# A change to a kernel

A Trainium2 kernel in Tile. Each change is traced through the code before it is run; then its result is given, and at the end why.

## The inputs

From the reference program:

~~~python
D_MODEL = 1024
BATCH = 1
SEQ = 128
DEPTH = 1
DEC_BATCH = 1
DEC_SEQ = 512
PAST_LEN = 128
GRID_W = 64
HA = 4
DKA = 128
DVA = 128
WA = HA * DVA
HB = 8
NB = 64
WB = HB * NB
R_DECAY = 64
R_AAA = 64
R_GATE = 128
RWKV_COLS = 3 * WB + 2 * R_DECAY + 2 * R_AAA + R_GATE
HC = 4
DHC = 128
WC = HC * DHC
D_FF = 2816
HGRN_CHUNK = 32
MLSTM_CHUNK = 64
RMS_EPS = 1e-6
RWKV_LN_EPS = 64e-5
IN_WIDTHS = (HA * DKA, HA * DKA, HA * DKA, WA, WA, RWKV_COLS, WC, WC, WC, WC, 4 * HC, 3 * D_MODEL)
D_IN = 3 * HA * DKA + 2 * WA + RWKV_COLS + 4 * WC + 4 * HC + 3 * D_MODEL
F32 = jnp.float32
kernel_name = 'hybrid_bidir_recurrent_diffusion_step'
~~~

The reference program's inputs, by name, type and shape:

~~~text
x_prompt: float32 [1, 128, 1024]
x_sample: float32 [1, 512, 1024]
state_hgrn: float32 [1, 1, 2, 4, 128, 128]
state_rwkv: float32 [1, 1, 2, 8, 64, 64]
state_mlstm_C: float32 [1, 1, 2, 4, 128, 128]
state_mlstm_n: float32 [1, 1, 2, 4, 128]
state_mlstm_m: float32 [1, 1, 2, 4]
c: float32 [1, 1024]
c_ctx: float32 [1024]
w_ada: float32 [1, 1024, 6144]
b_ada: float32 [1, 6144]
norms: float32 [1, 4, 1024]
w_in: float32 [1, 1024, 9616]
hgrn_lb: float32 [1, 512]
hgrn_norm: float32 [1, 512]
rwkv_mu: float32 [1, 4, 1920]
rwkv_w0: float32 [1, 2, 512]
rwkv_w2: float32 [1, 2, 64, 512]
rwkv_a0: float32 [1, 2, 512]
rwkv_a2: float32 [1, 2, 64, 512]
rwkv_g2: float32 [1, 128, 512]
rwkv_kk: float32 [1, 512]
rwkv_ka: float32 [1, 512]
rwkv_rk: float32 [1, 512]
rwkv_ln: float32 [1, 2, 512]
mlstm_gate_b: float32 [1, 4, 4]
mlstm_norm: float32 [1, 512]
w_branch: float32 [1, 3, 512, 1024]
w_out: float32 [1, 1024, 1024]
w_ffn_in: float32 [1, 1024, 5632]
w_ffn_out: float32 [1, 2816, 1024]
~~~

## The kernel

This version passes the check below. Parts that the changes do not touch are left out, as marked.

~~~python
from contextlib import ExitStack
import numpy as np
import concourse.bass as bass
import concourse.tile as tile
# ... lines 5 to 11 stand in the diff
T, TL, HN = 640, 512, 320
NE = 1
KD = 8
C_DECAY = float(np.exp(-0.5))
LN2 = float(np.log(2.0))
HQ, HFF, HFB, HI, HG, RW = 0, 512, 1024, 1536, 2048, 2560
MQ, MK, MV, MO, MG, GT = 4480, 4992, 5504, 6016, 6528, 6544
# ... lines 19 to 21 left out
def _mix(name, start):
    MIX_AT[name] = len(MIX)
    MIX.append(start)
# ... lines 25 to 39 left out
PC = {}
_np = 0
for _n, _w in (("b_ada", 48), ("norms", 32), ("mu", 60), ("w0", 8), ("a0", 8), ("kk", 4), ("ka", 4), ("rk", 4),
               ("ln", 8), ("lb", 4), ("hn", 4), ("mn", 4), ("gb", 1), ("m0", 1)):
    PC[_n] = _np
    _np += _w
NPC = _np
# ... lines 47 to 53 stand in the diff
COL_EPS6, COL_EPS64, COL_9LN2, COL_24LN2 = 0, 1, 2, 3
NMK = 12 * 64 + 7 * 128
def _consts():
    c = np.zeros((128, NCC), np.float32)
    p = np.arange(128)[:, None]
    j = np.arange(128)[None, :]
    def put(n, a):
        c[:, CC[n]:CC[n] + a.shape[1]] = a
    put("ident", (p == j) * 1.0)
    put("bones", (p // 64 == j // 64) * 1.0)
    put("bmean", (p // 64 == j // 64) / 64.0)
    s, t = p % 64, np.arange(64)[None, :]
    put("strict", (s < t) * 1.0)
    put("incl", (s <= t) * 1.0)
    put("strict_b", (s > t) * 1.0)
# ... lines 69 to 83 stand in the diff
            same = (s // (2 * b)) == (t // (2 * b))
            lower = same & ((s // b) % 2 == 1) & ((t // b) % 2 == 0)
            upper = same & ((s // b) % 2 == 0) & ((t // b) % 2 == 1)
            use = (upper if d == 0 else lower) if l == 0 else (lower if d == 0 else upper)
            m[:, (d * 6 + l) * 64:(d * 6 + l + 1) * 64] = use
    o = 12 * 64
# ... lines 90 to 96 stand in the diff
    for i, s in enumerate(starts):
        out[i] = w[:, s:s + width].reshape(K, 128, width).transpose(1, 0, 2)
    return out.reshape(len(starts), 128, K * width)
def _cols(a):
    return np.ascontiguousarray(a).reshape(-1, 128).T
def layout(i):
    g = {k: np.asarray(v) for k, v in i.items()}
    out = {}
    x = np.concatenate([g["x_sample"][0], g["x_prompt"][0]], axis=0)
    out["xT"] = x.T.reshape(KD, 128, T).transpose(1, 0, 2)
    out["cT"] = np.stack([g["c"][0], g["c_ctx"]], axis=1).reshape(KD, 128, 2).transpose(1, 0, 2)
# ... lines 108 to 110 left out
    mg = np.zeros((1024, 128), np.float32)
# ... lines 112 to 115 left out
    wv = np.zeros((8, 128, 4, 256), np.float32)
# ... lines 117 to 122 left out
    out["wbr"] = np.stack([g["w_branch"][0, b].reshape(4, 128, 4, 2, 128).transpose(2, 1, 3, 0, 4).reshape(4, 128, 1024)
                           for b in range(3)]).reshape(12, 128, 1024)
    out["wout"] = _blocks(g["w_out"][0], range(0, 1024, 128))
    st = []
    for j in range(22):
        st += [128 * j, 2816 + 128 * j]
    out["wff1"] = _blocks(g["w_ffn_in"][0], st)
    out["wff2"] = _blocks(g["w_ffn_out"][0], range(0, 1024, 128))
    pc = np.zeros((128, NPC), np.float32)
    def put(n, a):
        pc[:, PC[n]:PC[n] + a.shape[1]] = a
    put("b_ada", _cols(g["b_ada"]))
    put("norms", _cols(g["norms"]))
    put("mu", _cols(g["rwkv_mu"]))
    put("w0", _cols(g["rwkv_w0"]))
    put("a0", _cols(g["rwkv_a0"]))
    put("kk", _cols(g["rwkv_kk"]))
    put("ka", _cols(g["rwkv_ka"]))
    put("rk", _cols(g["rwkv_rk"]))
    put("ln", _cols(g["rwkv_ln"]))
    put("lb", _cols(g["hgrn_lb"]))
    put("hn", _cols(g["hgrn_norm"]))
    put("mn", _cols(g["mlstm_norm"]))
# ... lines 146 to 150 left out
    out["w2"] = g["rwkv_w2"][0].reshape(128, 512)
    out["a2"] = g["rwkv_a2"][0].reshape(128, 512)
    out["g2"] = g["rwkv_g2"][0]
    out["shg"] = g["state_hgrn"][0, 0].reshape(8, 128, 128).transpose(1, 0, 2)
    out["srw"] = g["state_rwkv"][0, 0].reshape(2, 4, 2, 64, 64).transpose(2, 4, 1, 0, 3).reshape(128, 4, 2, 64)
    cn = np.zeros((128, 8, 129), np.float32)
# ... lines 157 to 166 stand in the diff
    y = r["yT"].transpose(2, 1, 0).reshape(T, 1024)
    hg = r["ohg"].transpose(1, 0, 2).reshape(1, 1, 2, 4, 128, 128)
    rw = r["orw"].reshape(2, 64, 4, 2, 64).transpose(3, 2, 0, 4, 1).reshape(1, 1, 2, 8, 64, 64)
    cn = r["ocn"].transpose(1, 0, 2)
    c = cn[:, :, :128].reshape(1, 1, 2, 4, 128, 128)
    n = cn[:, :, 128].reshape(1, 1, 2, 4, 128)
# ... lines 173 to 184 stand in the diff
    def mul(out, a, b):
        tt(out, a, b, ALU.mult)
    def stt(out, a, s, b, op0, op1):
        dve.scalar_tensor_tensor(out, a, s, b, op0, op1)
    def ts(out, a, s1, s2=None, op0=ALU.mult, op1=ALU.add):
        if s2 is None:
# ... lines 191 to 197 left out
    with ExitStack() as top:
        cp = top.enter_context(tc.tile_pool(name="const", bufs=1))
        ps = top.enter_context(tc.tile_pool(name="ps", bufs=2, space=PSUM))
        raw_p = top.enter_context(tc.tile_pool(name="raw", bufs=3))
        ws_p = top.enter_context(tc.tile_pool(name="ws", bufs=3))
        hp = top.enter_context(tc.tile_pool(name="hp", bufs=1))
        cols = cp.tile([128, 8], F32, name="cols")
# ... lines 205 to 208 left out
        act.dma_start(cols, A["cst"][:, CC["cols"]:CC["cols"] + 8])
        def C(n, w=128):
            return cst[:, CC[n]:CC[n] + w]
        def col(i):
            return cols[:, i:i + 1]
# ... lines 214 to 219 left out
        def wsplit(src, n=1024):
            raw = wload(src, n)
            hi = ws_p.tile([128, 1024], F32R, name="whi")
            lo = ws_p.tile([128, 1024], F32R, name="wlo")
            act.copy(hi[:, :n], raw[:, :n])
            tt(lo[:, :n], raw[:, :n], f32(hi[:, :n]), ALU.subtract)
            return hi, lo
        def passes(w, x):
            return ((w[0], x[0]), (w[0], x[1]), (w[1], x[0]))
        def proj(wts, x, KB, evac):
            for n in range(2):
                acc = ps.tile([128, HN], F32, name="pj")
                i = 0
                for k in range(KB):
                    hi, lo, o = wts(k)
                    for a, b in passes((hi, lo), x):
                        mm(acc, a[:, o:o + 128], b[:, k, n * HN:(n + 1) * HN], i == 0, i == 3 * KB - 1)
# ... lines 237 to 244 stand in the diff
            def f(acc, n):
                act.activation(half(t, n), acc, AF.Copy, scale=scale)
            return f
        sc = cp.tile([128, KD, 2], F32, name="sc")
        act.activation(sc, cT, AF.Silu)
        mod = cp.tile([128, 48, 2], F32, name="mod")
        def ada(j):
# ... lines 252 to 256 left out
            tt(mod[:, j * 8:j * 8 + 8], acc, P("b_ada", j * 8, 8).unsqueeze(2).to_broadcast([128, 8, 2]), ALU.add)
        def modcols(i_norm, j_scale, name):
            a = cp.tile([128, KD, 2], F32, name=name)
            stt(a, mod[:, j_scale * 8:j_scale * 8 + 8], 1.0,
                P("norms", i_norm * 8, 8).unsqueeze(2).to_broadcast([128, KD, 2]), ALU.add, ALU.mult)
# ... lines 262 to 277 left out
        def modulate(xs, rstd, a, j_shift, pool_):
            hi = hp.tile([128, KD, T], F32R, name="h_hi")
            lo = hp.tile([128, KD, T], F32R, name="h_lo")
            for k in range(KD):
                t = pool_.tile([128, T], F32, name="mt", bufs=2)
                for s, e, c in RANGES:
                    stt(t[:, s:e], xs[k][:, s:e], a[:, k, c:c + 1], rstd[:, s:e], ALU.mult, ALU.mult)
                    b = mod[:, j_shift * 8 + k, c:c + 1]
                    act.activation(hi[:, k, s:e], t[:, s:e], AF.Identity, bias=b)
                    stt(lo[:, k, s:e], t[:, s:e], b, f32(hi[:, k, s:e]), ALU.add, ALU.subtract)
            return hi, lo
        with tc.tile_pool(name="st0", bufs=1) as s0:
# ... lines 290 to 308 stand in the diff
            with tc.tile_pool(name="ysp", bufs=1) as ysp, tc.tile_pool(name="gsig", bufs=2) as gsig_p:
                y = (ysp.tile([128, 4, T], F32R, name="y_hi"), ysp.tile([128, 4, T], F32R, name="y_lo"))
                for k in range(4):
                    act.copy(y[0][:, k], y32[:, k])
                    tt(y[1][:, k], y32[:, k], f32(y[0][:, k]), ALU.subtract)
                for mp in range(4):
                    hi, lo = wsplit(A["wbr"][b * 4 + mp])
                    for mi in range(2):
                        m = mp * 2 + mi
# ... lines 318 to 320 left out
                        mixproj(f"g{b}_{m}", h, ev_gate)
                        def ev(acc, n):
                            mh = half(merged[:, m], n)
                            if first:
                                stt(mh, half(gs, n), 1.0, acc, ALU.add, ALU.mult)
                            else:
# ... lines 327 to 333 stand in the diff
            rk_p = rs.enter_context(tc.tile_pool(name="rkv", bufs=2))
            tp = rs.enter_context(tc.tile_pool(name="rtmp", bufs=1))
            dp = rs.enter_context(tc.tile_pool(name="rdir", bufs=1))
            gp = rs.enter_context(tc.tile_pool(name="rgrp", bufs=2))
            w2 = lw.tile([128, 512], F32, name="w2")
            a2 = lw.tile([128, 512], F32, name="a2")
# ... lines 340 to 350 left out
            tt(cc[:, 1], P("mu", 0, 15), P("mu", 15, 15), ALU.add)
            tt(cc[:, 0], P("mu", 30, 15), P("mu", 45, 15), ALU.add)
            tt(cc[:, 0], cc[:, 0], cc[:, 1], ALU.add)
# ... lines 354 to 363 left out
            def shifted(name, j, out):
# ... lines 365 to 372 left out
                stt(o3[:, :, 1:], r3[:, :, :63], mu(0), o3[:, :, 1:], ALU.mult, ALU.add)
                stt(o3[:, :, :63], r3[:, :, 1:], mu(1), o3[:, :, :63], ALU.mult, ALU.add)
                c = TL + 64
                stt(out[:, c:c + 1], raw[:, c - 1:c], mu(0), out[:, c:c + 1], ALU.mult, ALU.add)
                stt(out[:, c - 1:c], raw[:, c:c + 1], mu(1), out[:, c - 1:c], ALU.mult, ALU.add)
                stt(out[:, 64:TL], raw[:, :TL - 64], mu(2), out[:, 64:TL], ALU.mult, ALU.add)
                stt(out[:, :TL - 64], raw[:, 64:TL], mu(3), out[:, :TL - 64], ALU.mult, ALU.add)
# ... lines 380 to 384 left out
            shifted("alo", 13, alo)
            shifted("glo", 14, glo)
            act.activation(glo, glo, AF.Tanh, scale=0.5)
            ts(glo, glo, 0.5, 0.5)
            dump("wlo", wlo)
            HS = ((0, 64), (64, 128))
# ... lines 391 to 396 stand in the diff
                    for dst, wt, lo_, i in ((tw, w2, wlo, d * 4 + p), (ta, a2, alo, 8 + d * 4 + p)):
                        acc = ps.tile([128, HN], F32, name="lr", tag="A")
                        mm(acc, wt[64 * d:64 * d + 64, p * 128:(p + 1) * 128], half(lo_[64 * d:64 * d + 64], n))
# ... lines 400 to 408 stand in the diff
                edge = 0 if d == 0 else 64
                last = 64 if d == 0 else 0
                pool.memset(Pe[:, :, edge:edge + 1], 1.0)
                act.activation(Pe[:, :, cur], v4(tw), AF.Exp, scale=-0.5 * C_DECAY)
                act.activation(tw, tw, AF.Exp, scale=0.5 * C_DECAY)
                iP = v4(tw)
                m1 = dp.tile([128, T], F32, name="m1")
                stt(m1, ta, 1.0, nkk, ALU.add, ALU.mult)
# ... lines 417 to 420 left out
                strict, incl = ("strict", "incl") if d == 0 else ("strict_b", "incl_b")
                def operands(c0, n):
# ... lines 423 to 428 left out
                    for e, (s0_, s1_) in enumerate(HS):
                        q0, q1 = HS[1 - e]
                        mul(AX[s0_:s1_, :n, e], v4(nkk)[s0_:s1_, cs], Pe[s0_:s1_, cs, prv])
                        stt(BK[s0_:s1_, :n, e], m1[s0_:s1_, cs], -0.5, iP[s0_:s1_, cs], ALU.mult, ALU.mult)
                        mul(BK[s0_:s1_, :n, 1 - e], m2[s0_:s1_, cs], iP[s0_:s1_, cs])
                        pool.tensor_copy(SV[q0:q1, :n, e], VT[q0:q1, cs])
# ... lines 435 to 441 stand in the diff
                        q0, q1 = HS[1 - e]
                        p1 = ps.tile([128, 4, 128], F32, name="p1", tag="A")
                        for i in range(n):
                            rhs = AX[s0_:s1_, i, 0:3:2] if e == 0 else AX[s0_:s1_, i, 1:3]
                            mm(p1[:, i], BK[s0_:s1_, i].rearrange("p a b -> p (a b)"), rhs)
                        def mk(nm, a, b):
                            return cst[a:b, CC[nm]:CC[nm] + 64].unsqueeze(1).to_broadcast([b - a, n, 64])
                        mul(Nt[s0_:s1_, :n], p1[s0_:s1_, :n, 0:64], mk(strict, s0_, s1_))
                        mul(AX[q0:q1, :n, e], p1[q0:q1, :n, 0:64], mk(strict, q0, q1))
                        mul(RR[:, e, :n], p1[:, :n, 64:128], mk(incl, 0, 128))
                    tr = ps.tile([128, 4, 128], F32, name="tr", tag="A")
                    BT = gp.tile([128, 4, 128], F32, name="BT")
# ... lines 454 to 459 stand in the diff
                        return msk[:, o:o + 64].unsqueeze(1).to_broadcast([128, n, 64])
                    Y = Es[0]
                    dve.copy_predicated(Y[:, :n], mki(0), Nt[:, :n])
                    Xt = gp.tile([128, 4, 64], F32, name="Xt")
                    dve.transpose(Xt[:, :n], Y[:, :n])
                    for l in range(1, 6):
# ... lines 466 to 472 left out
                            for s0_, s1_ in HS:
                                mm(y2[s0_:s1_, i], Es[l][s0_:s1_, i], Y[s0_:s1_, i])
                        Y = gp.tile([128, 4, 64], F32, name="Y")
                        act.copy(Y[:, :n], y2[:, :n])
                        if l < 5:
                            Xt = gp.tile([128, 4, 64], F32, name="Xt")
# ... lines 479 to 484 stand in the diff
                    for j, i in enumerate(order):
                        c = c0 + i
                        final = c == (9 if d == 0 else 8)
                        to = (SS, order[j + 1]) if j + 1 < n else nxt
                        z = ps.tile([128, 3, 64], F32, name="z", tag="D", bufs=1)
                        zs = gp.tile([128, 64], F32, name="zs")
# ... lines 491 to 497 left out
                        if final or to is not None:
# ... lines 499 to 502 left out
                            if final:
                                fs = gp.tile([128, 64], F32, name="fs", bufs=1)
                                stt(fs, z[:, 2], Pe[:, c, last:last + 1], sp_, ALU.mult, ALU.add)
                                sp.dma_start(A["orw"][:, p, d], fs)
                            else:
                                for e, (s0_, s1_) in enumerate(HS):
                                    stt(to[0][s0_:s1_, to[1], e], z[s0_:s1_, 2], Pe[s0_:s1_, c, last:last + 1],
                                        sp_[s0_:s1_], ALU.mult, ALU.add)
# ... lines 511 to 516 left out
                    else:
                        tt(dst, dst, oc[:, :n], ALU.add)
                done = []
                for gi, (c0, n) in enumerate(groups):
# ... lines 521 to 523 left out
                    for e, (s0_, s1_) in enumerate(HS):
                        if gi == 0:
                            sp.dma_start(SS[s0_:s1_, first, e], A["srw"][s0_:s1_, p, d])
                        elif gi == 2:
# ... lines 528 to 530 left out
                    done.append(g)
                    if gi:
                        scan(c0, n, g, None)
            def rwkv_pair(p):
                r = rk_p.tile([128, T], F32, name="r")
                k = rk_p.tile([128, T], F32, name="k")
                vx = rk_p.tile([128, T + 64], F32, name="v", bufs=1)
                v = vx[:, :T]
                shifted(f"r{p}", RB["r"] + p, r)
                shifted(f"k{p}", RB["k"] + p, k)
# ... lines 541 to 546 stand in the diff
                for n in range(2):
                    acc = ps.tile([128, HN], F32, name="kn", tag="A")
                    mm(acc, C("bones"), half(t1, n))
                    ts(half(nkk, n), acc, 1e-24, op0=ALU.max)
                act.activation(nkk, nkk, AF.Ln, scale=float(2 ** 18))
                act.activation(nkk, nkk, AF.Exp, scale=-0.5, bias=col(COL_9LN2))
                stt(nkk, k, P("kk", p), nkk, ALU.mult, ALU.mult)
# ... lines 554 to 567 left out
                stt(t2, r, P("rk", p), k, ALU.mult, ALU.mult)
                for n in range(2):
                    acc = ps.tile([128, HN], F32, name="bn", tag="A")
                    mm(acc, C("bones"), half(t2, n))
                    mul(half(v, n), acc, half(v, n))
                osum = rk_p.tile([128, T], F32, name="osum")
                for d in range(2):
# ... lines 575 to 580 stand in the diff
                    mm(acc, C("bmean"), half(osum, n))
                    tt(half(cen, n), half(osum, n), acc, ALU.subtract)
                t3 = tp.tile([128, T], F32, name="t1")
                act.activation(t3, cen, AF.Square)
                rs_ = tp.tile([128, T], F32, name="rs_")
                for n in range(2):
                    acc = ps.tile([128, HN], F32, name="vr", tag="A")
                    mm(acc, C("bmean"), half(t3, n))
                    act.activation(half(rs_, n), acc, AF.Ln, bias=col(COL_EPS64))
                act.activation(rs_, rs_, AF.Exp, scale=-0.5)
                stt(cen, cen, P("ln", p), rs_, ALU.mult, ALU.mult)
# ... lines 592 to 594 left out
                    mm(acc, g2[:, p * 128:(p + 1) * 128], half(glo, n))
                    mul(half(y32[:, p], n), half(cen, n), acc)
                dump(f"yb{p}", y32[:, p])
            for p in range(4):
                rwkv_pair(p)
        mg_p = mix.enter_context(tc.tile_pool(name="merged", bufs=1))
# ... lines 601 to 606 stand in the diff
                    acc = ps.tile([128, 256], F32, name="vp", tag="pj")
                    i = 0
                    for k in range(KD):
                        hi, lo = ws[k // 4]
                        o = (k % 4) * 256
                        sl = slice(t5 * 128, (t5 + 1) * 128)
                        for wt, xt in passes((hi, lo), h):
# ... lines 614 to 619 left out
        with ExitStack() as hs:
# ... lines 621 to 626 left out
            vproj(0, ev_v)
            lb = hv.tile([128, 3, 4], F32, name="lb")
            tt(lb[:, 0], P("lb", 0, 4), P("lb", 0, 4), ALU.subtract)
# ... lines 630 to 632 left out
            tt(lb[:, 1], lb[:, 1], lb[:, 1], ALU.subtract)
# ... lines 634 to 636 left out
            hhn = hv.tile([128, 4], F32, name="hhn")
            ts(hhn, P("hn", 0, 4), 0.5)
            def hgrn_head(hd):
                q = hb.tile([128, T], F32, name="hq")
                mixproj(f"hq{hd}", h, to_sb(q, 128.0 ** -0.5))
                b, kd, qe, khs, ebs = [], [], [], [], []
# ... lines 643 to 648 stand in the diff
                    act.activation(l, l, AF.Ln, scale=rub[:, hd:hd + 1], bias=rub[:, hd:hd + 1])
                    kk_ = hb.tile([128, T], F32, name=f"hk{d}", bufs=1)
                    stt(kk_, z, 0.0, l, ALU.max, ALU.add)
                    act.activation(kk_, kk_, AF.Exp, scale=-1.0)
                    lf = l
# ... lines 654 to 662 stand in the diff
                    mul(q_, q, eb)
                    end = 127 if d == 0 else 0
                    kh = ht.tile([128, T], F32, name="hkh")
                    tt(c5(kh), c5(bb)[:, :, end:end + 1].to_broadcast([128, 5, 128]), c5(bb), ALU.subtract)
                    act.activation(kh, kh, AF.Exp)
                    mul(kh, kh, kk_)
                    b.append(bb)
                    kd.append(kk_)
# ... lines 671 to 676 stand in the diff
                    sp.dma_start(S[:, 0 if d == 0 else 3], A["shg"][:, d * 4 + hd])
                    end = 127 if d == 0 else 0
                    for c in ((0, 1, 2, 4) if d == 0 else (3, 2, 1, 4)):
                        tr = ps.tile([128, 2, 128], F32, name="htr", tag="A")
                        pe.transpose(tr[:, 0], khs[d][:, c * 128:(c + 1) * 128], ident)
                        kt = ht.tile([128, 128], F32, name="hkt")
                        act.copy(kt, tr[:, 0])
                        mm(tr[:, 1], kt, vh[:, c, hd * 128:(hd + 1) * 128])
                        if c == 4:
                            fs = ht.tile([128, 128], F32, name="hfs")
                            act.copy(fs, tr[:, 1])
                            sp.dma_start(A["ohg"][:, d * 4 + hd], fs)
                        else:
# ... lines 690 to 695 stand in the diff
                        g = ps.tile([128, 4, 128], F32, name="hg_", tag="A")
                        for i in range(n):
                            sl = slice((c0 + i) * 128, (c0 + i + 1) * 128)
                            mm(g[:, i], T1[:, sl], T2[:, sl])
                        if li < 0:
                            act.copy(AT[:, c0:c0 + n], g[:, :n])
                        else:
                            o = 12 * 64 + li * 128
                            dve.copy_predicated(AT[:, c0:c0 + n],
                                                msk[:, o:o + 128].unsqueeze(1).to_broadcast([128, n, 128]), g[:, :n])
                for li, hh in enumerate((64, 32, 16, 8, 4, 2, 1)):
# ... lines 707 to 716 left out
                    tt(l1, fm, fl, ALU.subtract)
                    tt(r1, bm, br, ALU.subtract)
                    tt(l2, bl, bm, ALU.subtract)
                    tt(r2, fr, fm, ALU.subtract)
                    act.activation(T1, T1, AF.Exp)
                    act.activation(T2, T2, AF.Exp)
                    mul(l1, l1, lr(kd[0])[0])
                    mul(r1, r1, lr(kd[1])[1])
                    mul(T2, T2, q)
                    level(T1, T2, li - 1)
# ... lines 727 to 732 stand in the diff
                    for i in range(n):
                        c = c0 + i
                        sl = slice(c * 128, (c + 1) * 128)
                        mm(op[:, i], vh[:, c, hd * 128:(hd + 1) * 128], AT[:, c], True, c == 4)
                        if c < 4:
                            mm(op[:, i], SSs[0][:, c], qe[0][:, sl], False, False)
                            mm(op[:, i], SSs[1][:, c], qe[1][:, sl], False, True)
                    act.copy(c5(o)[:, c0:c0 + n], op[:, :n])
                if hd == 0:
                    dump("ho0", o)
# ... lines 743 to 750 left out
                stt(o, o, hhn[:, hd:hd + 1], rs_, ALU.mult, ALU.mult)
# ... lines 752 to 755 left out
                stt(th, th, 1.0, hgr, ALU.add, ALU.mult)
                mul(ya[:, hd], o, th)
                dump(f"ya{hd}", ya[:, hd])
            for hd in range(4):
                hgrn_head(hd)
        branch(0, ya, False)
        yc = y_p.tile([128, 4, T], F32, name="y32")
        with ExitStack() as ms:
            mv = ms.enter_context(tc.tile_pool(name="mv", bufs=1))
            mb = ms.enter_context(tc.tile_pool(name="mb", bufs=1))
            mt = ms.enter_context(tc.tile_pool(name="mt", bufs=2))
            v1 = mv.tile([128, 5, 4, 129], F32, name="v1")
            pool.memset(v1[:, :, :, 128:129], 1.0)
            def ev_v1(acc, nh, t5):
                act.copy(v1[:, t5, nh * 2:nh * 2 + 2, 0:128], acc.rearrange("p (a b) -> p a b", b=128))
            vproj(1, ev_v1)
            G = mb.tile([128, T], F32, name="G")
# ... lines 773 to 778 stand in the diff
            act.activation(LF, LF, AF.Exp, scale=-1.0)
            act.activation(LF, LF, AF.Ln, bias=1.0)
            stt(LF, G, 0.0, LF, ALU.min, ALU.subtract)
            IG = mb.tile([128, T], F32, name="IG")
            gc = mb.tile([128, T], F32, name="gc")
            mrow = mb.tile([128, T], F32, name="mrow")
            mp = mb.tile([128, 5], F32, name="mp")
            PK = mb.tile([128, 2, T], F32, name="PK")
            for t_ in (IG, gc, mrow, mp, PK):
                pool.memset(t_, 0.0)
            for d in range(2):
                R = slice(ROWS[d], ROWS[d] + 4)
# ... lines 791 to 798 stand in the diff
                                       0.0, ALU.add, ALU.max)
                m5 = c5(mrow)
                if d == 0:
                    dve.tensor_copy(mp[R, 0:1], pcol[R, PC["m0"]:PC["m0"] + 1])
                    dve.tensor_copy(mp[R, 1:4], m5[R, 0:3, 127])
                    sp.dma_start(A["om"][0], mrow[R, T - 1:T])
                else:
                    dve.tensor_copy(mp[R, 3:4], pcol[R, PC["m0"]:PC["m0"] + 1])
                    dve.tensor_copy(mp[R, 0:3], m5[R, 1:4, 0])
                    sp.dma_start(A["om"][1], mrow[R, TL:TL + 1])
            arow = mb.tile([128, T], F32, name="arow")
            urow = mb.tile([128, T], F32, name="urow")
            tt(arow, IG, gc, ALU.subtract)
            tt(urow, gc, mrow, ALU.subtract)
            wi = mb.tile([128, T], F32, name="wi")
            tt(c5(wi), c5(urow), mp.unsqueeze(2).to_broadcast([128, 5, 128]), ALU.add)
            wsr = mb.tile([128, T], F32, name="wsr")
            for d in range(2):
                R = slice(ROWS[d], ROWS[d] + 4)
                R2 = slice(ROWS[d] - 32, ROWS[d] - 28)
                end = 127 if d == 0 else 0
                tt(c5(wsr)[R], c5(arow)[R], c5(urow)[R, :, end:end + 1].to_broadcast([4, 5, 128]), ALU.add)
                dve.tensor_copy(PK[R, 0], arow[R])
                act.activation(PK[R2, 0], wi[R], AF.Exp)
                act.activation(PK[R, 1], wsr[R], AF.Exp)
                act.activation(PK[R2, 1], mrow[R], AF.Exp, scale=-1.0)
# ... lines 825 to 843 left out
                    mm(csp[:, d, hd], ident[:, r_:r_ + 1].to_broadcast([128, 128]), c5(PK[:, 0])[:, :, end])
            dve.tensor_copy(csb, csp)
            hmn = mb.tile([128, 4], F32, name="hmn")
            ts(hmn, P("mn", 0, 4), 0.5)
            def mlstm_head(hd):
                q = mt.tile([128, T], F32, name="mq")
# ... lines 850 to 855 stand in the diff
                    tr = ps.tile([128, 4, 128], F32, name="mktr", tag="A")
                    for i in range(n):
                        pe.transpose(tr[:, i], k[:, (c0 + i) * 128:(c0 + i + 1) * 128], ident)
                    act.copy(kt[:, c0:c0 + n], tr[:, :n])
                    s_ = ps.tile([128, 4, 128], F32, name="ms", tag="A")
                    for i in range(n):
                        sl = slice((c0 + i) * 128, (c0 + i + 1) * 128)
                        mm(s_[:, i], k[:, sl], q[:, sl])
                    for d, nm in enumerate(("caus", "caus_b")):
# ... lines 865 to 870 stand in the diff
                    mm(ubl, sel, urow[:, 0:TL])
                    mm(ubc, sel, urow[:, TL:T])
                    D = mt.tile([128, 5, 128], F32, name="mD", bufs=1)
                    for c in range(5):
                        src = ubl[:, c] if c < 4 else ubc[:, 0]
                        ts(D[:, c], src, tcol("a", d, hd, c), 0.0, ALU.add, ALU.min)
# ... lines 877 to 881 left out
                    for c in ((0, 1, 2, 3, 4) if d == 0 else (3, 2, 1, 0, 4)):
# ... lines 883 to 885 left out
                        if c < 4:
# ... lines 887 to 889 left out
                            tt(nd[:, c], np_[:, 0, 0:129], it, ALU.add)
# ... lines 891 to 901 left out
                        else:
                            stt(C2, Cn, csb[:, d, hd, c:c + 1], np_[:, 2, 0:129], ALU.mult, ALU.add)
                            Cn = C2
                    rd = mt.tile([128, 5], F32, name=f"rd{d}")
                    den = nd[:, :, 128]
                    stt(rd, den, -1.0, den, ALU.mult, ALU.max)
                    tt(rd, rd, tcol("em", d, hd), ALU.max)
# ... lines 909 to 914 stand in the diff
                for c in range(5):
                    ts(hh[:, c], nds[0][:, c, 0:128], rds[0][:, c:c + 1])
                    stt(hh[:, c], nds[1][:, c, 0:128], rds[1][:, c:c + 1], hh[:, c], ALU.mult, ALU.add)
                    act.activation(sq, hh[:, c], AF.Square, accum_out=ssq[:, c:c + 1])
                act.activation(ssq, ssq, AF.Ln, scale=1.0 / 128, bias=col(COL_EPS6))
                act.activation(ssq, ssq, AF.Exp, scale=-0.5)
# ... lines 921 to 927 left out
                for c0, n in ((0, 4), (4, 1)):
                    tr = ps.tile([128, 4, 128], F32, name="mhtr", tag="A")
                    for i in range(n):
                        pe.transpose(tr[:, i], hh[:, c0 + i], ident)
                    mul(c5(yc[:, hd])[:, c0:c0 + n], tr[:, :n], c5(og)[:, c0:c0 + n])
                dump(f"yc{hd}", yc[:, hd])
# ... lines 934 to 939 stand in the diff
        g1c = cp.tile([128, KD, 2], F32, name="g1c")
# ... lines 941 to 946 stand in the diff
            stt(mhl[1][:, k], merged[:, k], 0.5, f32(mhl[0][:, k]), ALU.mult, ALU.subtract)
            dump(f"merged{k}", f32(mhl[0][:, k]))
        mix.close()
        with ExitStack() as fs_:
            xd = fs_.enter_context(tc.tile_pool(name="xd", bufs=1, space=bass.MemoryType.DRAM))
            x1d = xd.tile([128, KD, T], F32, name="x1d")
            def residual(x1, y, rstd, g, tp_):
                for k in range(KD):
                    t = tp_.tile([128, T], F32, name="rt", bufs=2)
                    for s, e, c in RANGES:
                        stt(t[:, s:e], y[:, k, s:e], g[:, k, c:c + 1], rstd[:, s:e], ALU.mult, ALU.mult)
                    tt(x1[:, k], x1[:, k], t, ALU.add)
            with tc.tile_pool(name="op", bufs=1) as op_:
                mo = op_.tile([128, KD, T], F32, name="mo")
# ... lines 961 to 968 stand in the diff
                    sp.dma_start(x1d[:, k], x1[:, k])
                r2 = rms_rstd([x1[:, k] for k in range(KD)], op_, 1024.0)
                h2 = modulate([x1[:, k] for k in range(KD)], r2, a2c, 3, op_)
                for k in range(KD):
                    dump(f"x1_{k}", x1[:, k])
            ap_ = fs_.enter_context(tc.tile_pool(name="act", bufs=1))
            ah = ap_.tile([128, 22, T], F32R, name="ah")
            al = ap_.tile([128, 22, T], F32R, name="al")
            with tc.tile_pool(name="ft", bufs=2) as ft:
                for j in range(22):
                    u = ft.tile([128, T], F32, name="u")
                    sg = ft.tile([128, T], F32, name="sg")
                    def ev_s(acc, n):
# ... lines 982 to 987 stand in the diff
                    proj(lambda k: (hi2, lo2, k * 128), h2, KD, ev_u)
                    act.copy(ah[:, j], u)
                    tt(al[:, j], u, f32(ah[:, j]), ALU.subtract)
# ... lines 991 to 1000 stand in the diff
                    for s, e, c in RANGES:
                        stt(t[:, s:e], yo[:, k, s:e], g2c[:, k, c:c + 1], r3[:, s:e], ALU.mult, ALU.mult)
                    xr = fo.tile([128, T], F32, name="xr", bufs=2)
                    sp.dma_start(xr, x1d[:, k])
                    tt(t, xr, t, ALU.add)
                    sp.dma_start(A["yT"][:, k], t)
# ... lines 1007 to 1020 left out
~~~

## The check

Each version is built for the chip and then run in the instruction-level simulator with its race detector on. The run must end, and the outputs must be finite and agree with the reference within bounds. A version can fail by a data race, a semaphore race, a deadlock, NaN or inf, wrong values, a read of memory that it has not written, or a refusal by the build. The simulator fills memory that was never written with NaN and refuses most reads of bytes that still belong to an earlier tile. Tile gives a tile its slot at its first write; tiles of one tag take their slots in the order in which the code first writes them, while other ready work may be reordered; a deadlock over slots is found when the kernel is built. The race detector takes semaphore waits and drains, with what follows from them, as order. Queue order serves between TensorE's matmuls and transposes, except in the row-tile case below; on another engine it does not order a compute instruction's write after an earlier compute instruction's read, whatever the distance. It also counts as data races, when nothing orders them, two engines on one PSUM bank and 32-partition quadrant, reads included; two matmuls from different row tiles of one tiling mode into one bank and quadrant; and two Pool instructions in which different Q7 cores both read or both write the same 16 partitions, the cores being counted from each operand's start partition. A wait on an engine's compute instruction covers its earlier compute instructions. Most reads of SBUF or PSUM bytes last written under another tensor's name are refused, padding included.

## Change 1, to the kernel above

~~~diff
--- before.py
+++ after.py
@@ -5,7 +5,8 @@
 from concourse import mybir
 F32 = mybir.dt.float32
 F32R = mybir.dt.float32r
-I32 = mybir.dt.int32
+F16 = mybir.dt.float16
+U8 = mybir.dt.uint8
 AF = mybir.ActivationFunctionType
 ALU = mybir.AluOpType
 PSUM = bass.MemoryType.PSUM
@@ -47,7 +48,7 @@
 CC = {}
 _nc = 0
 for _n, _w in (("ident", 128), ("bones", 128), ("bmean", 128), ("strict", 64), ("incl", 64), ("strict_b", 64),
-               ("incl_b", 64), ("caus", 128), ("caus_b", 128), ("r64", T), ("r128", T), ("cols", 8)):
+               ("incl_b", 64), ("caus", 128), ("caus_b", 128), ("id2", 64), ("cols", 8)):
     CC[_n] = _nc
     _nc += _w
 NCC = _nc
@@ -69,15 +70,15 @@
     put("incl_b", (s >= t) * 1.0)
     put("caus", (p <= j) * 1.0)
     put("caus_b", (p >= j) * 1.0)
-    tt = np.arange(T)[None, :] + 0 * p
-    put("r64", (tt % 64 != 0) * 1.0)
-    put("r128", (tt % 128 != 0) * 1.0)
+    put("id2", (s == t) * 1.0)
     cols = np.zeros((128, 8))
     cols[:, COL_EPS6] = 1e-6
     cols[:, COL_EPS64] = 64e-5
     cols[:, COL_9LN2] = 9 * LN2
     put("cols", cols)
-    m = np.zeros((128, NMK), np.int32)
+    tt = np.arange(T)[None, :] + 0 * p
+    r = np.concatenate([(tt % 64 != 0), (tt % 128 != 0), (s == t), p == j], axis=1).astype(np.float16)
+    m = np.zeros((128, NMK), np.uint8)
     for d in range(2):
         for l in range(6):
             b = 1 << l
@@ -90,7 +91,7 @@
     for i, h in enumerate((32, 16, 8, 4, 2, 1)):
         m[:, o + i * 128:o + (i + 1) * 128] = (p // (2 * h) == j // (2 * h)) & (p // h != j // h)
     m[:, o + 6 * 128:] = p == j
-    return c, m
+    return c, m, r
 def _blocks(w, starts, width=128):
     K = w.shape[0] // 128
     out = np.zeros((len(starts), 128, K, width), np.float32)
@@ -157,10 +158,10 @@
     cn[:, :, :128] = g["state_mlstm_C"][0, 0].reshape(8, 128, 128).transpose(1, 0, 2)
     cn[:, :, 128] = g["state_mlstm_n"][0, 0].reshape(8, 128).T
     out["scn"] = cn
-    out["cst"], out["msk"] = _consts()
+    out["cst"], out["msk"], out["c16"] = _consts()
     return {k: np.ascontiguousarray(v) for k, v in out.items()}
 _INS = ["xT", "cT", "wada", "wmix", "wv", "wbr", "wout", "wff1", "wff2", "pcol", "w2", "a2", "g2", "shg", "srw", "scn",
-        "cst", "msk"]
+        "cst", "msk", "c16"]
 _OUTS = [("yT", (128, KD, T)), ("ohg", (128, 8, 128)), ("orw", (128, 4, 2, 64)), ("ocn", (128, 8, 129)),
          ("om", (2, 4, 1))]
 def unlayout(r):
@@ -173,12 +174,15 @@
     m = r["om"].reshape(1, 1, 2, 4)
     return tuple(np.ascontiguousarray(a) for a in (y[None, TL:], y[None, :TL], hg, rw, c, n, m))
 DBG = {}
+PH = []
 def build(tc, **A):
     nc = tc.nc
     dve, act, pe, pool, sp = nc.vector, nc.scalar, nc.tensor, nc.gpsimd, nc.sync
     X = ExitStack()
     def dump(name, ap):
-        if name in DBG:
+        if name == "PH":
+            PH.append((int(nc.get_next_instruction_name().split("-")[1]), ap))
+        elif name in DBG:
             sp.dma_start(DBG[name], ap)
     def tt(out, a, b, op):
         dve.tensor_tensor(out, a, b, op)
@@ -237,8 +241,10 @@
                         i += 1
                 evac(acc, n)
         def mixproj(name, x, evac):
+            dump("PH", "proj_" + name[:2])
             hi, lo = wsplit(A["wmix"][MIX_AT[name]])
             proj(lambda k: (hi, lo, k * 128), x, KD, evac)
+            dump("PH", "after_" + name[:2])
         def half(t, n):
             return t[:, n * HN:(n + 1) * HN]
         def to_sb(t, scale=1.0):
@@ -290,19 +296,26 @@
             xT = s0.tile([128, KD, T], F32, name="xT")
             for k in range(0, KD, 2):
                 sp.dma_start(xT[:, k:k + 2], A["xT"][:, k:k + 2])
+            dump("PH", "st0")
             rstd = rms_rstd([xT[:, k] for k in range(KD)], s0, 1024.0)
+            dump("PH", "ada0")
             ada(0)
             ada(1)
             a1 = modcols(0, 1, "a1")
+            dump("PH", "mod0")
             h = modulate([xT[:, k] for k in range(KD)], rstd, a1, 0, s0)
         for k in range(KD):
             dump(f"h{k}", f32(h[0][:, k]))
         mix = ExitStack()
         mc_p = mix.enter_context(tc.tile_pool(name="mixconst", bufs=1))
         cst = mc_p.tile([128, CC["cols"]], F32, name="cst")
-        msk = mc_p.tile([128, NMK], I32, name="msk")
+        msk = mc_p.tile([128, NMK], U8, name="msk")
+        c16 = mc_p.tile([128, 2 * T + 192], F16, name="c16")
         act.dma_start(cst, A["cst"][:, :CC["cols"]])
         act.dma_start(msk, A["msk"])
+        act.dma_start(c16, A["c16"])
+        r64, r128 = c16[:, 0:T], c16[:, T:2 * T]
+        i2h = c16[:, 2 * T:2 * T + 64]
         ident = C("ident")
         y_p = mix.enter_context(tc.tile_pool(name="ybr", bufs=1))
         def branch(b, y32, first):
@@ -327,7 +340,8 @@
                                 t = gsig_p.tile([128, HN], F32, name="gt")
                                 stt(t, half(gs, n), 1.0, acc, ALU.add, ALU.mult)
                                 tt(mh, mh, t, ALU.add)
-                        proj(lambda k: (hi, lo, mi * 512 + k * 128), y, 4, ev)
+                        dump("PH", "branch")
+                    proj(lambda k: (hi, lo, mi * 512 + k * 128), y, 4, ev)
         y32 = y_p.tile([128, 4, T], F32, name="y32")
         with ExitStack() as rs:
             lw = rs.enter_context(tc.tile_pool(name="lw", bufs=1))
@@ -391,6 +405,7 @@
             def v4(t):
                 return t.rearrange("p (c t) -> p c t", t=64)
             def rwkv_dir(p, d, r, k, nkk, VT, osum):
+                dump("PH", "rw_elem")
                 tw = dp.tile([128, T], F32, name="tw")
                 ta = dp.tile([128, T], F32, name="ta")
                 for n in range(2):
@@ -400,9 +415,9 @@
                         act.activation(half(dst, n), acc, AF.Tanh, scale=0.5, bias=hw0[:, i:i + 1])
                 ts(tw, tw, 1.0, op0=ALU.add)
                 if d == 0:
-                    dve.tensor_tensor_scan(tw, C("r64", T), tw, 0.0, ALU.mult, ALU.add)
+                    dve.tensor_tensor_scan(tw, r64, tw, 0.0, ALU.mult, ALU.add)
                 else:
-                    dve.tensor_tensor_scan(tw[:, ::-1], C("r64", T), tw[:, ::-1], 0.0, ALU.mult, ALU.add)
+                    dve.tensor_tensor_scan(tw[:, ::-1], r64, tw[:, ::-1], 0.0, ALU.mult, ALU.add)
                 Pe = dp.tile([128, 10, 65], F32, name="Pe", bufs=2)
                 cur = slice(1, 65) if d == 0 else slice(0, 64)
                 prv = slice(0, 64) if d == 0 else slice(1, 65)
@@ -435,7 +450,9 @@
                         pool.tensor_copy(SS[q0:q1, :n, e], VT[q0:q1, cs])
                     return AX, BK, SV, SS
                 def prepare(gi, c0, n):
+                    dump("PH", "rw_opnd")
                     AX, BK, SV, SS = operands(c0, n)
+                    dump("PH", "rw_p1")
                     Nt = gp.tile([128, 4, 64], F32, name="Nt")
                     RR = gp.tile([128, 2, 4, 64], F32, name="RR")
                     for e, (s0_, s1_) in enumerate(HS):
@@ -454,6 +471,7 @@
                     for i in range(n):
                         pe.transpose(tr[:, i], BK[:, i].rearrange("p a b -> p (a b)"), ident)
                     act.copy(BT[:, :n], tr[:, :n])
+                    dump("PH", "rw_inv")
                     Es = E[d][gi % NE]
                     def mki(l):
                         o = (d * 6 + l) * 64
@@ -479,6 +497,7 @@
                             dve.transpose(Xt[:, :n], y2[:, :n])
                     return AX, SV, SS, RR, BT, Y
                 def scan(c0, n, this, nxt):
+                    dump("PH", "rw_scan")
                     AX, SV, SS, RR, BT, Y = this
                     oc = ps.tile([128, 4, 64], F32, name="oc", tag="Cc", bufs=1)
                     order = list(range(n) if d == 0 else range(n - 1, -1, -1))
@@ -541,6 +560,7 @@
                 shifted(f"v{p}", RB["v"] + p, v)
                 if p == 0:
                     dump("r0", r)
+                dump("PH", "rw_pre")
                 nkk = rk_p.tile([128, T], F32, name="nkk", bufs=1)
                 t1 = tp.tile([128, T], F32, name="t1")
                 act.activation(t1, k, AF.Square, scale=P("kk", p))
@@ -575,6 +595,7 @@
                     rwkv_dir(p, d, r, k, nkk, VT, osum)
                 if p == 0:
                     dump("osum0", osum)
+                dump("PH", "rw_post")
                 cen = tp.tile([128, T], F32, name="cen")
                 for n in range(2):
                     acc = ps.tile([128, HN], F32, name="mn", tag="A")
@@ -601,6 +622,7 @@
         merged = mg_p.tile([128, KD, T], F32, name="merged")
         branch(1, y32, True)
         def vproj(a, evac):
+            dump("PH", "vproj")
             for nh in range(2):
                 ws = [wsplit(A["wv"][a * 4 + nh * 2 + kh]) for kh in range(2)]
                 for t5 in range(5):
@@ -643,6 +665,7 @@
                 for d in range(2):
                     z = ht.tile([128, T], F32, name="hz")
                     mixproj(f"hf{'fb'[d]}{hd}", h, to_sb(z))
+                    dump("PH", "hg_elem")
                     l = ht.tile([128, T], F32, name="hl", bufs=1)
                     act.activation(l, z, AF.Abs)
                     act.activation(l, l, AF.Exp, scale=-1.0)
@@ -654,9 +677,9 @@
                     stt(lf, z, 0.0, l, ALU.min, ALU.subtract)
                     bb = hb.tile([128, T], F32, name=f"hb{d}", bufs=1)
                     if d == 0:
-                        dve.tensor_tensor_scan(bb, C("r128", T), lf, 0.0, ALU.mult, ALU.add)
+                        dve.tensor_tensor_scan(bb, r128, lf, 0.0, ALU.mult, ALU.add)
                     else:
-                        dve.tensor_tensor_scan(bb[:, ::-1], C("r128", T), lf[:, ::-1], 0.0, ALU.mult, ALU.add)
+                        dve.tensor_tensor_scan(bb[:, ::-1], r128, lf[:, ::-1], 0.0, ALU.mult, ALU.add)
                     eb = hb.tile([128, T], F32, name=f"heb{d}", bufs=1)
                     act.activation(eb, bb, AF.Exp)
                     q_ = hb.tile([128, T], F32, name=f"hqe{d}", bufs=1)
@@ -671,6 +694,7 @@
                     qe.append(q_)
                     khs.append(kh)
                     ebs.append(eb)
+                dump("PH", "hg_state")
                 SSs = []
                 for d in range(2):
                     S = hb.tile([128, 5, 128], F32, name=f"hS{d}", bufs=1)
@@ -690,6 +714,7 @@
                             cn = c + 1 if d == 0 else c - 1
                             stt(S[:, cn], S[:, c], c5(ebs[d])[:, c, end:end + 1], tr[:, 1], ALU.mult, ALU.add)
                     SSs.append(S)
+                dump("PH", "hg_level")
                 AT = hb.tile([128, 5, 128], F32, name="hAT", bufs=1)
                 def level(T1, T2, li):
                     for c0, n in ((0, 4), (4, 1)):
@@ -727,6 +752,7 @@
                 T1 = ht.tile([128, T], F32, name="hT1")
                 tt(T1, kd[0], kd[1], ALU.add)
                 level(T1, q, 6)
+                dump("PH", "hg_out")
                 o = hb.tile([128, T], F32, name="ho", bufs=1)
                 for c0, n in ((0, 4), (4, 1)):
                     op = ps.tile([128, 4, 128], F32, name="hop", tag="B")
@@ -773,6 +799,7 @@
             def ev_g(acc, n):
                 act.activation(half(G, n), acc, AF.Identity, bias=P("gb"))
             mixproj("mg", h, ev_g)
+            dump("PH", "ml_gates")
             ROWS = (32, 96)
             LF = mb.tile([128, T], F32, name="LF")
             act.activation(LF, G, AF.Abs)
@@ -791,8 +818,7 @@
                 R2 = slice(ROWS[d] - 32, ROWS[d] - 28)
                 st = 1 if d == 0 else -1
                 dve.tensor_copy(IG[R], G[R2])
-                r128 = cst[R, CC["r128"]:CC["r128"] + T]
-                dve.tensor_tensor_scan(gc[R, ::st], r128, LF[R, ::st], 0.0, ALU.mult, ALU.add)
+                dve.tensor_tensor_scan(gc[R, ::st], r128[R], LF[R, ::st], 0.0, ALU.mult, ALU.add)
                 dve.tensor_tensor_scan(mrow[R, 0:TL][:, ::st], LF[R, 0:TL][:, ::st], IG[R, 0:TL][:, ::st],
                                        pcol[R, PC["m0"]:PC["m0"] + 1], ALU.add, ALU.max)
                 dve.tensor_tensor_scan(mrow[R, TL:][:, ::st], LF[R, TL:][:, ::st], IG[R, TL:][:, ::st],
@@ -850,6 +876,7 @@
                 k = mt.tile([128, T], F32, name="mk")
                 mixproj(f"mq{hd}", h, to_sb(q))
                 mixproj(f"mk{hd}", h, to_sb(k, 128.0 ** -0.5))
+                dump("PH", "ml_head")
                 kt = mt.tile([128, 5, 128], F32, name="mkt")
                 Sd = [mt.tile([128, 5, 128], F32, name=f"mS{d}", bufs=1) for d in range(2)]
                 for c0, n in ((0, 4), (4, 1)):
@@ -865,6 +892,7 @@
                         mul(Sd[d][:, c0:c0 + n], s_[:, :n], C(nm).unsqueeze(1).to_broadcast([128, n, 128]))
                 nds, rds = [], []
                 for d in range(2):
+                    dump("PH", "ml_dir")
                     ubl = ps.tile([128, 4, 128], F32, name="ubl", tag="B")
                     ubc = ps.tile([128, 1, 128], F32, name="ubc", tag="B")
                     sel = ident[:, ROWS[d] + hd:ROWS[d] + hd + 1].to_broadcast([128, 128])
@@ -909,6 +937,7 @@
                     dve.reciprocal(rd, rd)
                     nds.append(nd)
                     rds.append(rd)
+                dump("PH", "ml_post")
                 hh = mt.tile([128, 5, 128], F32, name="mh", bufs=1)
                 ssq = mt.tile([128, 5], F32, name="ssq")
                 sq = mt.tile([128, 128], F32, name="msq")
@@ -934,6 +963,7 @@
             for hd in range(4):
                 mlstm_head(hd)
         branch(2, yc, False)
+        dump("PH", "ada2")
         for j in range(2, 6):
             ada(j)
         a2c = modcols(2, 4, "a2c")
@@ -941,6 +971,7 @@
         g2c = cp.tile([128, KD, 2], F32, name="g2c")
         mul(g1c, mod[:, 16:24], P("norms", 8, 8).unsqueeze(2).to_broadcast([128, KD, 2]))
         mul(g2c, mod[:, 40:48], P("norms", 24, 8).unsqueeze(2).to_broadcast([128, KD, 2]))
+        dump("PH", "merged")
         mhl = (hp.tile([128, KD, T], F32R, name="h_hi"), hp.tile([128, KD, T], F32R, name="h_lo"))
         for k in range(KD):
             act.activation(mhl[0][:, k], merged[:, k], AF.Copy, scale=0.5)
@@ -961,8 +992,10 @@
                 x1 = op_.tile([128, KD, T], F32, name="x1")
                 sp.dma_start(x1, A["xT"])
                 for m in range(KD):
+                    dump("PH", "wout")
                     hi, lo = wsplit(A["wout"][m])
                     proj(lambda k: (hi, lo, k * 128), mhl, KD, to_sb(mo[:, m]))
+                dump("PH", "res1")
                 r1 = rms_rstd([mo[:, k] for k in range(KD)], op_, 1024.0)
                 residual(x1, mo, r1, g1c, op_)
                 for k in range(KD):
@@ -982,6 +1015,7 @@
                         act.activation(half(sg, n), acc, AF.Silu)
                     def ev_u(acc, n):
                         mul(half(u, n), half(sg, n), acc)
+                    dump("PH", "ff1")
                     hi, lo = wsplit(A["wff1"][2 * j + 1])
                     proj(lambda k: (hi, lo, k * 128), h2, KD, ev_s)
                     hi2, lo2 = wsplit(A["wff1"][2 * j])
@@ -991,10 +1025,12 @@
             with tc.tile_pool(name="fo", bufs=1) as fo:
                 yo = hp.tile([128, KD, T], F32, name="yo", tag="h_hi")
                 for m in range(KD):
+                    dump("PH", "ff2")
                     wts = []
                     for k0, kn in ((0, 8), (8, 8), (16, 6)):
                         wts.append(wsplit(A["wff2"][m][:, k0 * 128:(k0 + kn) * 128], kn * 128))
                     proj(lambda k: (*wts[k // 8], (k % 8) * 128), (ah, al), 22, to_sb(yo[:, m]))
+                dump("PH", "res2")
                 r3 = rms_rstd([yo[:, k] for k in range(KD)], fo, 1024.0)
                 for k in range(KD):
                     t = fo.tile([128, T], F32, name="rt", bufs=2)
~~~

### Trace

1. Hunks in diff order.
 - Header: `I32` goes; `F16` and `U8` come.
 - `CC`: `r64` and `r128` (T columns each) go, `id2` (64) comes. `cols` stays last.
 - `_consts`: a third result `r` (f16, 128 x (2T+192)), and masks in uint8. `layout` and `_INS` gain `c16`.
 - `dump`: the name "PH" appends to the list `PH`. About thirty `dump("PH", ...)` calls are added through the file.
 - Mixconst pool: `msk` becomes U8, and a new tile `c16` [128, 2T+192] F16 comes with an `act.dma_start` and the views `r64`, `r128`, `i2h`.
 - `branch`: a dump is added at the depth of the `mi` body, and the line `proj(lambda k: (hi, lo, mi * 512 + k * 128), y, 4, ev)` moves four columns left, to the depth of `for mi in range(2)`.
 - RWKV, HGRN and mLSTM scans: the multiplier becomes `r64`, `r128` or `r128[R]`.

2. The dump calls. Does "PH" issue a DMA or read a tile? The branch is `PH.append((int(nc.get_next_instruction_name().split("-")[1]), ap))`, where `ap` is a string. The `elif name in DBG` path is the old one. No instruction is added, so no order changes. Whether the name splits into a number rests on the builder; nothing printed contradicts it.

3. Constants. `r` concatenates `(tt % 64 != 0)` with 640 columns, `(tt % 128 != 0)` with 640, `(s == t)` with 64 and `p == j` with 128. That is 1472 columns, and 2T+192 = 1472, so tile and array agree. `r64 = c16[:, 0:T]` is columns 0..639 and `r128` is 640..1279, in the order of the concatenation. The values 0 and 1 are exact in f16. `put("id2", ...)` writes 64 columns at `CC["id2"]`, whose width is 64. `cst` has `CC["cols"]` columns, and its DMA source is `A["cst"][:, :CC["cols"]]`, so the shapes agree.

4. Are the f16 bytes written before the scans read them? `act.dma_start(c16, A["c16"])` fills the whole tile under its own name before any scan in code order, and Tile tracks that write against later reads. The input exists through `out["c16"]` and `_INS`. This closes.

5. Scan operands. In `dve.tensor_tensor_scan(tw, r64, tw, 0.0, ...)` the first input is f16 and the second F32, both in SBUF from partition 0. The Trainium skill's Vector engine page gives internal compute as FP32, so the f16 stream is converted on load. In mLSTM, `r128[R]` with R = 32..35 or 96..99 starts in the same quadrant as `LF[R]`, so the page's hang clause for inputs in different quadrants is not met. Reversal applies to data and output; the multiplier runs forward. For d=1 the reset positions of `r128` in reversed index are 0, 128, and so on, as with the old constant.

6. Masks. `dve.copy_predicated(Y[:, :n], mki(0), Nt[:, :n])` now has a uint8 mask. Its values are bool 0/1 stored into `np.zeros((128, NMK), np.uint8)`, and the DMA source has the same dtype, so there is no cast on the ACT queue. The Trainium skill does not say which mask dtypes this instruction takes; a 1-byte operand may start anywhere. No printed line refuses it.

7. Space. `cst` loses 1280 F32 columns and gains 64. `msk` falls to a quarter. `c16` adds 2944 bytes per partition. The pool shrinks, so no sum is needed.

8. `branch`, the moved line. Let mp = 0. `hi, lo = wsplit(A["wbr"][b * 4 + 0])`. First trip, mi = 0: m = 0; `mixproj(f"g{b}_{m}", h, ev_gate)` makes the gate for m = 0; `ev` is defined but nothing calls it; the dump runs. Second trip, mi = 1: m = 1, gate for m = 1, `ev` redefined. The loop ends and `proj(...)` runs once. Its lambda sees mi = 1, so its offsets are 512 + k*128 for k = 0..3. `ev` sees m = 1 and the last `gs`, so `mh = half(merged[:, 1], n)` for n = 0, 1.
 Middle trip, mp = 2: only m = 5 is produced. Last trip, mp = 3: only m = 7. In all, the columns m = 1, 3, 5, 7 of `merged` are written, and 0, 2, 4, 6 are not.

9. Does something else write the even blocks? `merged = mg_p.tile([128, KD, T], F32, name="merged")` is followed directly by `branch(1, y32, True)`; there is no memset between. Under `first`, `ev` does `stt(mh, half(gs, n), 1.0, acc, ...)`, which would be the initialising write. `branch(0, ya, False)` and `branch(2, yc, False)` run the same loop, so they too only update odd m with `tt(mh, mh, t, ALU.add)`. The left-out lines before `mixproj` inside the `mi` loop stand ahead of `ev`, and nothing printed suggests they touch `merged`.

10. Who reads the even blocks? `for k in range(KD): act.activation(mhl[0][:, k], merged[:, k], AF.Copy, scale=0.5)` starts at k = 0, which is `merged[:, 0]`, and `stt(mhl[1][:, k], merged[:, k], 0.5, ...)` reads it again. Those 640 F32 per partition were never written under the name `merged`. `mg_p` is opened after the `with ExitStack() as rs` block closes, so its bytes may be ones that the RWKV pools used; then they hold another tensor's data. If they were fresh, they would hold the NaN fill. Either way the read is of bytes that `merged` never wrote.

11. Could this surface as a deadlock first? `merged` obtains its slot at its first write, for m = 1, and is live from then. The gate tiles rotate in `gsig` with bufs=2; the even one has a writer and no later reader, so it can be released. `whi`/`wlo` of `wbr` stay held across two `mixproj` calls. For one `wsplit` of `wbr` plus one live `wsplit` of a gate, three `ws` buffers suffice, since each gate's set is released after its own projection. No cycle appears.

12. Remaining places. The `PH` dumps in `vproj`, `wout`, `ff1` and `ff2` stand before unmoved lines, and their loops are unchanged. `i2h` has no reader in the printed lines. The other hunks close as above.

13. Weighing. The dedented `proj` in `branch` is certain on every schedule: four of the eight blocks of `merged` have no writer, and the copy into `mhl` reads block 0. The refusal of that read comes before any output could be compared. The uint8 mask is a lesser doubt at build time. The forecast is a read of memory that was not written under that tile's name.

Verdict before the run: it reads memory that it has not written, or goes out of bounds (chance of passing: 4 in 100).

### Result

The version read memory that it had not written, or went out of bounds.

~~~text
RuntimeError: Attempt to read data for sbuf tensor merged_7093 (id: 779) accessed memory that's potentially conflicting with
  - w2_383 (line 352, 
~~~

## Why change 1 failed

Another version passed the same check. Against the failing version:

~~~diff
--- before.py
+++ after.py
@@ -341,7 +341,7 @@
                                 stt(t, half(gs, n), 1.0, acc, ALU.add, ALU.mult)
                                 tt(mh, mh, t, ALU.add)
                         dump("PH", "branch")
-                    proj(lambda k: (hi, lo, mi * 512 + k * 128), y, 4, ev)
+                        proj(lambda k: (hi, lo, mi * 512 + k * 128), y, 4, ev)
         y32 = y_p.tile([128, 4, T], F32, name="y32")
         with ExitStack() as rs:
             lw = rs.enter_context(tc.tile_pool(name="lw", bufs=1))
~~~

In the failing version `proj(lambda k: (hi, lo, mi * 512 + k * 128), y, 4, ev)` stands at the depth of `for mi in range(2)`, so it runs once per `mp`, after the inner loop, with `mi` = 1 and `m` = 2·`mp` + 1. Each branch call therefore writes `merged[:, 1]`, `[:, 3]`, `[:, 5]` and `[:, 7]`. Blocks 0, 2, 4 and 6 get no write: the only initialising line is `stt(mh, half(gs, n), 1.0, acc, ALU.add, ALU.mult)` inside `ev`, and no printed line fills `merged` otherwise.

`act.activation(mhl[0][:, k], merged[:, k], AF.Copy, scale=0.5)` then reads block 0. `mg_p` opens after the RWKV pools close, so those bytes still belong to an earlier tile. The message names `merged_7093` as the tensor read and `w2_383` as the first tile that its bytes may conflict with; the RWKV tile `w2 = lw.tile([128, 512], F32, name="w2")` is the likely one. That the reading instruction is this activation is likely too, as the message does not print it. The rule, that most reads of bytes last written under another tensor's name are refused, comes from the check's text.

The repair indents the `proj` line, so it runs for every `mi` and all eight blocks are written: a cure. By the code a chip would also be harmed: half the blocks of the merged branches would be stale bytes (not run).

The trace in hindsight. The forecast was right. Step 8 decided it by running the loop: one `proj` per `mp`, odd `m` only. Steps 9 and 10 completed it: no other printed writer, and a read starting at `merged[:, 0]`. Step 10 left open whether the bytes were fresh or an RWKV tile's; the message, naming `w2_383`, settles the latter. The build doubts in steps 2 and 6 (the instruction-name split, the uint8 mask) are settled for the check by the passing version, which keeps both. Recounts hold: 1472 columns, 2944 bytes, four blocks of eight. Step 9 rested partly on the left-out lines before `mixproj`. Step 11's claim on release of the gate tile was inference.

To carry over. When an edit that only adds log calls also shifts a line's indentation in a Python-unrolled loop, count how often that line now runs and which blocks of its output still get a first write.
